# Output projection of the mixer moved from fp32 matmuls to a three-product float32r split, with new hi/lo buffers, semaphores and a reordered SBUF layout

A Trainium2 kernel in raw Bass, reviewed for correctness before it was run.

## The reference

~~~python
import math, functools
import jax, jax.numpy as jnp
from jax import lax
import numpy as np
D_MODEL = 1024
BATCH = 1
SEQ = 256
DEPTH = 1
CHUNK = 64
DN_HEADS = 8
DN_HEAD_DIM = 64
DN_WIDTH = DN_HEADS * DN_HEAD_DIM
CONV_WIDTH = 4
POOL_GROUPS = 4
POOL_WINDOWS = (2, 4, 8, 16)
POOL_WIDTH = D_MODEL // 2
POOL_GROUP_DIM = POOL_WIDTH // POOL_GROUPS
N_BRANCH = 2
IN_WIDTH = 3 * DN_WIDTH + DN_WIDTH + 2 * DN_HEADS + POOL_WIDTH + N_BRANCH * D_MODEL
N_EXPERTS = 32
TOP_K = 4
D_FF = D_MODEL
SWIGLU_LIMIT = 7.0
SWIGLU_ALPHA = 1.702
NORM_EPS = 1e-6
kernel_name = "hybrid_deltanet_pool_moe_block"
def rms_norm(x, g):
    xf = x.astype(jnp.float32)
    y = xf * lax.rsqrt(jnp.mean(xf * xf, axis=-1, keepdims=True) + NORM_EPS)
    return (y * g.astype(jnp.float32)).astype(x.dtype)
def l2_normalize(t):
    return t * lax.rsqrt(jnp.sum(t * t, axis=-1, keepdims=True) + NORM_EPS)
def causal_depthwise_conv(u, w):
    K = w.shape[0]
    L = u.shape[1]
    up = jnp.pad(u, ((0, 0), (K - 1, 0), (0, 0)))
    return sum(up[:, j:j + L] * w[j] for j in range(K))
def chunked_gated_delta_rule(q, k, v, beta, g):
    B, H, L, dk = q.shape
    dv = v.shape[-1]
    n = L // CHUNK
    rs = lambda t: t.reshape(B, H, n, CHUNK, *t.shape[3:])
    q, k, v, beta, g = rs(q), rs(k), rs(v), rs(beta), rs(g)
    G = jnp.cumsum(g, axis=-1)
    causal = jnp.tril(jnp.ones((CHUNK, CHUNK), dtype=bool))
    strict = jnp.tril(jnp.ones((CHUNK, CHUNK), dtype=bool), -1)
    decay = jnp.exp(jnp.where(causal, G[..., :, None] - G[..., None, :], -jnp.inf))
    kk = jnp.einsum('bhncd,bhned->bhnce', k, k)
    A = jnp.where(strict, beta[..., :, None] * kk * decay, 0.0)
    eye = jnp.eye(CHUNK, dtype=jnp.float32)
    T = lax.linalg.triangular_solve(eye + A, jnp.broadcast_to(eye, A.shape),
                                    left_side=True, lower=True)
    eG = jnp.exp(G)
    W = jnp.einsum('bhnce,bhned->bhncd', T, k * (beta * eG)[..., None])
    U = jnp.einsum('bhnce,bhned->bhncd', T, v * beta[..., None])
    qk = jnp.einsum('bhncd,bhned->bhnce', q, k) * decay
    qg = q * eG[..., None]
    kd = k * jnp.exp(G[..., -1:] - G)[..., None]
    glast = jnp.exp(G[..., -1])
    def step(S, inp):
        Wc, Uc, qkc, qgc, kdc, gc = inp
        v_new = Uc - jnp.einsum('bhcd,bhdv->bhcv', Wc, S)
        o = jnp.einsum('bhcd,bhdv->bhcv', qgc, S) + jnp.einsum('bhce,bhev->bhcv', qkc, v_new)
        S = S * gc[..., None, None] + jnp.einsum('bhcd,bhcv->bhdv', kdc, v_new)
        return S, o
    xs = tuple(jnp.moveaxis(t, 2, 0) for t in (W, U, qk, qg, kd, glast))
    S0 = jnp.zeros((B, H, dk, dv), jnp.float32)
    _, o = lax.scan(step, S0, xs)
    return jnp.moveaxis(o, 0, 2).reshape(B, H, L, dv)
def trailing_mean(u, w):
    L = u.shape[1]
    cs = jnp.cumsum(u.astype(jnp.float32), axis=1)
    cs = jnp.pad(cs, ((0, 0), (w, 0), (0, 0)))
    window_sum = cs[:, w:] - cs[:, :L]
    count = jnp.minimum(jnp.arange(L) + 1, w).astype(jnp.float32)
    return (window_sum / count[None, :, None]).astype(u.dtype)
def multiscale_pool(u, pool_w, pool_scale):
    B, L, _ = u.shape
    ug = u.reshape(B, L, POOL_GROUPS, POOL_GROUP_DIM)
    pooled = jnp.stack([trailing_mean(ug[:, :, i], POOL_WINDOWS[i]) for i in range(POOL_GROUPS)],
                       axis=2) - ug
    y = jnp.einsum('blgc,gcd->blgd', pooled, pool_w)
    return y.reshape(B, L, POOL_WIDTH) * pool_scale
def moe_ffn(h, w_router, b_router, w_gate_up, b_gate_up, w_down, b_down):
    B, L, D = h.shape
    t = h.reshape(B * L, D)
    logits = (t @ w_router + b_router).astype(jnp.float32)
    top_v, top_i = lax.top_k(logits, TOP_K)
    top_w = jax.nn.softmax(top_v, axis=-1)
    comb = jnp.sum(jax.nn.one_hot(top_i, N_EXPERTS, dtype=jnp.float32) * top_w[..., None],
                   axis=1).astype(h.dtype)
    y = jnp.zeros_like(t)
    for e in range(N_EXPERTS):
        gu = t @ w_gate_up[e] + b_gate_up[e]
        gate, up = gu[:, :D_FF], gu[:, D_FF:]
        gate = jnp.minimum(gate, SWIGLU_LIMIT)
        up = jnp.clip(up, -SWIGLU_LIMIT, SWIGLU_LIMIT)
        act = gate * jax.nn.sigmoid(SWIGLU_ALPHA * gate) * (up + 1.0)
        y = y + comb[:, e:e + 1] * (act @ w_down[e] + b_down[e])
    return y.reshape(B, L, D)
def setup_inputs(seed: int = 0) -> dict:
    key = jax.random.key(seed)
    ks = jax.random.split(key, 24)
    f32 = jnp.float32
    nrm = lambda k, shape, s: jax.random.normal(k, shape, f32) * s
    dt = jnp.exp(jax.random.uniform(ks[4], (DEPTH, DN_HEADS), f32,
                                    math.log(1e-3), math.log(1e-1)))
    return {
        "x": jax.random.normal(ks[0], (BATCH, SEQ, D_MODEL), f32),
        "g_mix": 1.0 + nrm(ks[1], (DEPTH, D_MODEL), 0.02),
        "w_in": nrm(ks[2], (DEPTH, D_MODEL, IN_WIDTH), D_MODEL ** -0.5),
        "conv_w": nrm(ks[3], (DEPTH, CONV_WIDTH, 3 * DN_WIDTH), CONV_WIDTH ** -0.5),
        "a_log": jnp.log(jax.random.uniform(ks[5], (DEPTH, DN_HEADS), f32, 1.0, 16.0)),
        "dt_bias": dt + jnp.log(-jnp.expm1(-dt)),
        "dn_norm": 1.0 + nrm(ks[6], (DEPTH, DN_HEAD_DIM), 0.02),
        "w_up_a": nrm(ks[7], (DEPTH, DN_WIDTH, D_MODEL), DN_WIDTH ** -0.5),
        "pool_w": nrm(ks[8], (DEPTH, POOL_GROUPS, POOL_GROUP_DIM, POOL_GROUP_DIM), POOL_GROUP_DIM ** -0.5),
        "pool_scale": 1.0 + nrm(ks[9], (DEPTH, POOL_WIDTH), 0.02),
        "w_up_b": nrm(ks[10], (DEPTH, POOL_WIDTH, D_MODEL), POOL_WIDTH ** -0.5),
        "w_out": nrm(ks[11], (DEPTH, D_MODEL, D_MODEL), D_MODEL ** -0.5),
        "g_ffn": 1.0 + nrm(ks[12], (DEPTH, D_MODEL), 0.02),
        "w_router": nrm(ks[13], (DEPTH, D_MODEL, N_EXPERTS), D_MODEL ** -0.5),
        "b_router": nrm(ks[14], (DEPTH, N_EXPERTS), 0.01),
        "w_gate_up": nrm(ks[15], (DEPTH, N_EXPERTS, D_MODEL, 2 * D_FF), D_MODEL ** -0.5),
        "b_gate_up": nrm(ks[16], (DEPTH, N_EXPERTS, 2 * D_FF), 0.01),
        "w_down": nrm(ks[17], (DEPTH, N_EXPERTS, D_FF, D_MODEL), D_FF ** -0.5),
        "b_down": nrm(ks[18], (DEPTH, N_EXPERTS, D_MODEL), 0.01),
        "g_final": 1.0 + nrm(ks[19], (D_MODEL,), 0.02),
    }
def reference(x, g_mix, w_in, conv_w, a_log, dt_bias, dn_norm, w_up_a, pool_w, pool_scale,
              w_up_b, w_out, g_ffn, w_router, b_router, w_gate_up, b_gate_up, w_down, b_down,
              g_final):
    f32 = jnp.float32
    B, L, D = x.shape
    sizes = [3 * DN_WIDTH, DN_WIDTH, DN_HEADS, DN_HEADS, POOL_WIDTH]
    split_idx = [int(s) for s in np.cumsum(sizes)]
    for l in range(DEPTH):
        h = rms_norm(x, g_mix[l])
        p = h @ w_in[l]
        qkv, z, b_raw, a_raw, u, gates = jnp.split(p, split_idx, axis=-1)
        qkv = jax.nn.silu(causal_depthwise_conv(qkv, conv_w[l]))
        q, k, v = jnp.split(qkv, 3, axis=-1)
        heads = lambda t: t.reshape(B, L, DN_HEADS, DN_HEAD_DIM).transpose(0, 2, 1, 3).astype(f32)
        q = l2_normalize(heads(q)) * (DN_HEAD_DIM ** -0.5)
        k = l2_normalize(heads(k))
        v = heads(v)
        beta = jax.nn.sigmoid(b_raw.astype(f32)).transpose(0, 2, 1)
        g = (-jnp.exp(a_log[l].astype(f32))
             * jax.nn.softplus(a_raw.astype(f32) + dt_bias[l].astype(f32))).transpose(0, 2, 1)
        o = chunked_gated_delta_rule(q, k, v, beta, g).transpose(0, 2, 1, 3)
        o = rms_norm(o, dn_norm[l]) * jax.nn.silu(z.reshape(B, L, DN_HEADS, DN_HEAD_DIM).astype(f32))
        y_a = o.reshape(B, L, DN_WIDTH).astype(x.dtype) @ w_up_a[l]
        y_b = multiscale_pool(u, pool_w[l], pool_scale[l]) @ w_up_b[l]
        gate_a, gate_b = jnp.split(jax.nn.sigmoid(gates), N_BRANCH, axis=-1)
        x = x + (gate_a * y_a + gate_b * y_b) @ w_out[l]
        x = x + moe_ffn(rms_norm(x, g_ffn[l]), w_router[l], b_router[l], w_gate_up[l],
                        b_gate_up[l], w_down[l], b_down[l])
    return rms_norm(x, g_final)
_drawn_inputs = setup_inputs
def setup_inputs(seed=0):
    import zlib
    import numpy as np
    out = dict(_drawn_inputs(seed))
    spreads = {}
    factors = {'dn_norm': 2.827,
     'b_gate_up': 8.0,
     'b_down': 24.017,
     'g_final': 23.0,
     'pool_scale': 3.717,
     'b_router': 3.071}
    for name, (base, spread) in spreads.items():
        noise = np.random.default_rng([zlib.crc32(name.encode()), seed]).standard_normal(out[name].shape)
        drawn = base * np.exp(spread * noise) if base else spread * noise
        out[name] = __import__('jax').numpy.asarray(drawn.astype(out[name].dtype))
    for name, factor in factors.items():
        out[name] = (out[name] * factor).astype(out[name].dtype)
    return out
~~~

## The kernel before

This version passed the check below.

Parts that the change does not touch are left out, as marked.

~~~python
from contextlib import ExitStack
import concourse.bass as bass
import numpy as np
from concourse import mybir
F32 = mybir.dt.float32
F32R = mybir.dt.float32r
I32 = mybir.dt.int32
ALU = mybir.AluOpType
ACT = mybir.ActivationFunctionType
AX = mybir.AxisListType
P = 128
D = 1024
L = 256
TT = L // P
KD = D // P
HEADS, HD = 8, 64
HP = HEADS // 2
C = 64
NCH = L // C
SLOTS = HP * NCH
HALF = SLOTS // 2
DN = HEADS * HD
TAPS = 4
POOLS = (2, 4, 8, 16)
UPAD = 16
E = 32
TOP_K = 4
F = D
LIMIT, ALPHA = 7.0, 1.702
EPS = 1e-6
CAP = 64
ROUNDS = L // CAP
UNIT = 2 * D
GU_UNITS = KD
WD_UNITS = F // P // 2
UNITS = GU_UNITS + WD_UNITS
RING = 16
BATCH = 4
GROUP = 4
assert GROUP * UNITS % RING == 0 and E % GROUP == 0
LEVELS = (2, 4, 8, 16, 32)
# ... lines 42 to 48 left out
NCONST = _at
# ... lines 50 to 54 left out
NPARAM = _at
MARK, GONE = -3.2e38, -3.3e38
# ... lines 57 to 87 left out
GROUPS = ([("k", K0), ("k", K0 + 256), ("q", Q0), ("q", Q0 + 256), ("v", V0), ("v", V0 + 256),
           ("u", U0), ("u", U0 + 256)] + [("gb", GB0 + 256 * i) for i in range(4)]
          + [("z", Z0), ("z", Z0 + 256)] + [("ga", GA0 + 256 * i) for i in range(4)])
W_SLOTS = 4
POOL_GROUPS = 8
WUSE = ([("in", g) for g in range(len(GROUPS))] + [("pool", 0), ("pool", 1)]
        + [("ub", i) for i in range(4)] + [("ua", i) for i in range(4)]
        + [("wo", i) for i in range(4)])
W_ON_DVE = ("ub", "ua", "wo")
def wuse(kind, i):
    n = WUSE.index((kind, i))
    dve = kind in W_ON_DVE
    return n, sum((k in W_ON_DVE) == dve for k, _ in WUSE[:n + 1])
JOBS = ([(n, h) for n in ("KT", "VT", "KK", "KQ", "AT") for h in (0, 1)]
# ... lines 102 to 108 left out
JOB = {j: n for n, j in enumerate(JOBS)}
# ... lines 110 to 146 left out
    order.append(("osum",))
    filler()
    order.append(("ospread",))
    filler(30)
    return order
ORDER = schedule()
def on_act(job):
    return job[0][0:2] in ("KT", "VT", "AT", "TN", "NT", "WT", "U", "O")
def act_number(job):
    return sum(on_act(j) for j in JOBS[:JOB[job] + 1])
def build_program(nc, x, consts, params, w_in, pool_w, w_up_a, w_up_b, w_out, w_router,
                  w_gate_up, b_gate_up, w_down, b_down, g_final, out):
    with ExitStack() as ctx:
        below = GU_UNITS * UNIT
        with nc.sbuf_tensor("below_rounded", [P, below], F32):
            with nc.sbuf_tensor("rounded", [P, WD_UNITS * UNIT + (2 + 4 + 8) * D], F32R) as rounded:
                pass
        place, used = {}, [-below]
        def sb(name, shape, dt=F32):
            place[name] = used[0]
            used[0] += -(-int(np.prod(shape[1:])) // 8) * 8
            return ctx.enter_context(nc.sbuf_tensor(name, shape, dt))
        def rounded_at(name, first, size):
            return rounded[:, place[name] + first:place[name] + first + size]
        def sem(name):
            return ctx.enter_context(nc.semaphore(name))
        ps = ctx.enter_context(nc.psum_tensor("ps", [P, 8, 512], F32))
        ring = sb("ring", [P, UNITS, UNIT])
        hT = sb("hT", [P, KD, L])
        wring = sb("wring", [P, 2, KD, 256])
        wout = sb("wout", [P, KD, D])
        cst = sb("cst", [P, NCONST])
        par = sb("par", [P, NPARAM])
        xs = sb("xs", [P, TT, D])
        mo = sb("mo", [P, 6144])
        gates = mo[:, 0:4096].rearrange("p (s k n) -> p s k n", s=2, k=KD)
        zT = mo[:, 4096:5120].rearrange("p (b n) -> p b n", b=HP)
        TTm = mo[:, 5120:6144].rearrange("p (s n) -> p s n", s=SLOTS)
        ub = sb("ub", [P, 2, 4, UPAD + L])
        wrt = sb("wrt", [P, KD, E])
        state = sb("state", [P, 3, HP, C])
        sm = sb("sm", [P, 512])
        flag = sb("flag", [1, 2], I32)
        scr = ring[:, 0:GU_UNITS, :].rearrange("p u n -> p (u n)")
        CP = 4 + L
        cpad = scr[:, 0:12 * CP].rearrange("p (b n) -> p b n", b=12)
        o = 12 * CP
        cq = scr[:, o:o + 12 * L].rearrange("p (b n) -> p b n", b=12)
        kT, qT, vT = cq[:, 0:4], cq[:, 4:8], cq[:, 8:12]
        o += 12 * L
        def slots(at):
            return scr[:, at:at + SLOTS * C].rearrange("p (s n) -> p s n", s=SLOTS)
        Kb, kd, vtok, F1, F2, A, qkT, egr = (slots(o + i * SLOTS * C) for i in range(8))
        o += 8 * SLOTS * C
        LT = [slots(o), slots(0)]
        AT, N = slots(SLOTS * C), slots(2 * SLOTS * C)
        T, ktok = (wout[:, i].rearrange("p (s n) -> p s n", s=SLOTS) for i in range(2))
        def k_rows(a):
            return a.rearrange("p (k n) -> p k n", k=KD)
        wslot = [wring[:, 0], wring[:, 1]] + [k_rows(ring[:, GU_UNITS + u, :]) for u in (1, 3)]
        w_hi = [k_rows(rounded_at("wout", i * D, 2 * D)) for i in (2, 4)]
        w_lo = [k_rows(rounded_at(name, first, 2 * D)) for name, first in (
            ("wring", 0), ("wring", 2 * D), ("ring", (GU_UNITS + 1) * UNIT),
            ("ring", (GU_UNITS + 3) * UNIT))]
        hT_hi, hT_lo = k_rows(rounded_at("hT", 0, 2 * D)), k_rows(rounded_at("ring", GU_UNITS * UNIT, 2 * D))
        h_full = k_rows(ring[:, GU_UNITS + 2, :])
        poolw = wout[:, 6, 0:4 * P].rearrange("p (g n) -> p g n", g=4)
        w_ba = k_rows(wout[:, 6, 4 * P:5 * P])
        WT, U = A, AT
        xn = cq.rearrange("p b n -> p (b n)")[:, 0:TT * D].rearrange("p (t n) -> p t n", t=TT)
        sq = TTm.rearrange("p s n -> p (s n)").rearrange("p (b n) -> p b n", b=HP)
        sg = zT[:, 0:2, :]
        zsig = F1.rearrange("p s n -> p (s n)").rearrange("p (b n) -> p b n", b=HP)
        usum = F2.rearrange("p s n -> p (s n)")[:, 0:3 * (UPAD + L)].rearrange("p (g n) -> p g n", g=3)
        gtri = ub.rearrange("p a b n -> p (a b n)")[:, 0:TT * HEADS * P].rearrange(
            "p (t h n) -> p t h n", t=TT, h=HEADS)
        oT = kT
        S, Sg, vnew = state[:, 0], state[:, 1], state[:, 2]
        upa = wring.rearrange("p s k n -> p (s k n)").rearrange("p (k n) -> p k n", k=4)
        upb = ring[:, GU_UNITS + 2:GU_UNITS + 4, :].rearrange("p u n -> p (u n)").rearrange(
            "p (k n) -> p k n", k=4)
        late_slots = wout.rearrange("p (u a) n -> p u (a n)", a=UNIT // D)
        def unit_slot(u):
            s = u % RING
# ... lines 231 to 238 left out
        NPOS = ROUNDS * E + 1
# ... lines 240 to 261 left out
        av, ab, sp_, gtok, beta_t = (sm[:, 16 + 16 * i:32 + 16 * i].rearrange("p (t h) -> p t h", t=TT)
                                     for i in range(5))
        ea = sm[:, 96:104]
        colG, colB, colL, eG, bEG, kdf, egl = (sm[:, 112 + 16 * i:128 + 16 * i] for i in range(7))
        x_landed = [sem(f"x_landed{t}") for t in range(TT)]
        tables_landed = sem("tables_landed")
        small_landed = sem("small_landed")
        w_landed = [sem(f"w_landed{s}") for s in range(W_SLOTS)]
        upa_landed, upb_landed, wout_landed = sem("upa_landed"), sem("upb_landed"), sem("wout_landed")
        late_landed = sem("late_landed")
        out_landed = sem("out_landed")
        pads_zeroed = sem("pads_zeroed")
        ss_ready, var_sqrt, rstd_ready = sem("ss_ready"), sem("var_sqrt"), sem("rstd_ready")
        h_hi_ready, h_split = sem("h_hi_ready"), sem("h_split")
        w_hi_ready, w_lo_pool, w_lo_dve = sem("w_hi_ready"), sem("w_lo_pool"), sem("w_lo_dve")
        xn_ready, xT_done, hT_ready = sem("xn_ready"), sem("xT_done"), sem("hT_ready")
        w_done, w_act, w_dve = sem("w_done"), sem("w_act"), sem("w_dve")
        conv_ready, sig_ready, silu_ready = sem("conv_ready"), sem("sig_ready"), sem("silu_ready")
        sq_ready, sumsq_done, norm_sqrt, normed = (sem("sq_ready"), sem("sumsq_done"),
                                                   sem("norm_sqrt"), sem("normed"))
        ba_done, ba_read, sp_exp, decay_act = sem("ba_done"), sem("ba_read"), sem("sp_exp"), sem("decay_act")
        g_ready, cols_done, cols_ready, cols_exp, cols_all = (sem("g_ready"), sem("cols_done"),
                                                              sem("cols_ready"), sem("cols_exp"), sem("cols_all"))
        rows_done, rows_exp, rows_diff, f_exp, f_ready = (sem("rows_done"), sem("rows_exp"),
                                                          sem("rows_diff"), sem("f_exp"), sem("f_ready"))
        dn_pe, dn_dve, dn_act = sem("dn_pe"), sem("dn_dve"), sem("dn_act")
        tok_scaled, lt_ready = sem("tok_scaled"), sem("lt_ready")
        base_ready, base_t_ready = sem("base_ready"), sem("base_t_ready")
        qg_ready, s_ready = sem("qg_ready"), sem("s_ready")
        z_ready, pooled_ready, pool_step = sem("z_ready"), sem("pooled_ready"), sem("pool_step")
        inv_ready, norms_spread, o_ready = sem("inv_ready"), sem("norms_spread"), sem("o_ready")
        mix_ready, x1_ready, xn2_ready = sem("mix_ready"), sem("x1_ready"), sem("xn2_ready")
        x2T_done, h2T_ready, logits_done = sem("x2T_done"), sem("h2T_ready"), sem("logits_done")
        soft_in, soft_exp, mask_ready, count_done, route_ready = (
# ... lines 296 to 309 left out
        def bank_q(job):
            r = JOB[job] % 3
            return [ps[0:C, 2 + 2 * r, :], ps[C:P, 3 + 2 * r, :]]
        def after_job(eng, job):
            eng.wait_ge(dn_dve, JOB[job] + 1)
            if on_act(job):
                eng.wait_ge(dn_act, act_number(job))
        def flat_banks(first, n):
            return ps[:, first:first + 2, :].rearrange("p b m -> p (b m)").rearrange(
                "p (s n) -> p s n", n=n)
        def hslots(a, h):
            return a[:, h * HALF:(h + 1) * HALF, :]
        def bc(a, n):
            return a.unsqueeze(2).to_broadcast([a.shape[0], a.shape[1], n])
        def rep(a, m):
            return a.unsqueeze(1).to_broadcast([a.shape[0], m, a.shape[1]])
        def chunk(a, n):
            return a.rearrange("p (hp n) c -> p hp n c", hp=HP)[:, :, n, :]
        def low_part(eng, g, ready):
            for b in range(2):
                eng.wait_ge(w_hi_ready, 2 * g + b + 1)
                c = slice(b * P, (b + 1) * P)
                eng.tensor_tensor(w_lo[g % W_SLOTS][:, :, c], wslot[g % W_SLOTS][:, :, c],
                                  w_hi[g % 2][:, :, c].bitcast(F32), ALU.subtract).then_inc(ready, 1)
        block = ctx.enter_context(nc.Block())
        @block.sync
        def _(sp):
            for t in range(TT):
                sp.dma_start(xs[:, t], x[t * P:(t + 1) * P, :]).then_inc(x_landed[t], 16)
            sp.dma_start(cst[:], consts).then_inc(tables_landed, 16)
            sp.dma_start(par[:], params).then_inc(tables_landed, 16)
            w_rows = w_in.rearrange("(k p) n -> p k n", p=P)
            def load_group(g):
                if g >= W_SLOTS:
                    sp.wait_ge(w_done, wuse("in", g - W_SLOTS)[0] + 1)
                col = GROUPS[g][1]
                sp.dma_start(wslot[g % W_SLOTS], w_rows[:, :, col:col + 256]).then_inc(
                    w_landed[g % W_SLOTS], 16)
            load_group(0)
            sp.dma_start(w_ba, w_rows[:, :, BA0:BA0 + 2 * HEADS]).then_inc(small_landed, 16)
# ... lines 350 to 352 left out
            for g in range(2, len(GROUPS)):
                load_group(g)
                if g == len(GROUPS) - 1:
                    sp.wait_ge(w_done, wuse("in", g - 2)[0] + 1)
                    sp.dma_start(upb, w_up_b.rearrange("(k p) n -> p k n", p=P)).then_inc(upb_landed, 16)
            def load_unit(e, u, slot):
# ... lines 359 to 366 left out
                ins.then_inc(unit_landed[slot % RING], 16)
            def load_bias(e):
                sp.dma_start(b_gu, b_gate_up[bass.ds(e, 1), :]).then_inc(bias_landed, 16)
            sp.wait_ge(w_done, wuse("pool", 1)[0] + 1)
            for a in (0, 4):
                sp.dma_start(wout[:, a:a + 4], w_out.rearrange("(k p) n -> p k n", p=P)[
                    :, a:a + 4, :]).then_inc(wout_landed, 16)
            sp.dma_start(upa, w_up_a.rearrange("(k p) n -> p k n", p=P)).then_inc(upa_landed, 16)
            sp.wait_ge(o_ready, HP)
            for u in range(GU_UNITS):
                load_unit(0, u, u)
            sp.wait_ge(w_done, wuse("ua", 3)[0] + 1)
            load_bias(0)
            sp.dma_start(b_dn, b_down).then_inc(late_landed, 16)
            sp.dma_start(gfin, g_final.to_broadcast([P, D])).then_inc(late_landed, 16)
            for u in range(GU_UNITS, UNITS):
                load_unit(0, u, u)
            sp.wait_ge(w_done, wuse("wo", 3)[0] + 1)
            for u in range(RING - UNITS):
                load_unit(1, u, UNITS + u)
            def load_expert(g, m, e, first=0):
                for u in range(first, UNITS):
                    n = UNITS * m + u
                    if u == RING - UNITS:
                        sp.wait_ge(bias_used, GROUP * g + m)
                        load_bias(e)
                    sp.wait_ge(unit_used, GROUP * UNITS * g + n - RING + 1)
                    load_unit(e, u, n)
            load_expert(0, 1, 1, RING - UNITS)
            for m in range(2, GROUP):
                load_expert(0, m, m)
            with sp.Fori(1, E // GROUP) as g:
                for m in range(GROUP):
                    load_expert(g, m, GROUP * g + m)
# ... lines 401 to 413 left out
        def _(pe):
            def bank_free(kind, i):
                n = wuse(kind, i)[0]
                if n >= 2:
                    k2, i2 = WUSE[n - 2]
                    pe.wait_ge(w_dve if k2 in W_ON_DVE else w_act, wuse(k2, i2)[1])
                return n % 2
            def project(g, b):
# ... lines 422 to 437 left out
                if b == 1:
                    mm.then_inc(w_done, 1)
            def job(name, h):
                j = JOB[(name, h)]
# ... lines 442 to 577 left out
            def up_project(kind, i, w, v):
                bank = bank_free(kind, i)
                for b in range(2):
                    m = 2 * i + b
                    for k in range(4):
                        mm = pe.matmul(ps[:, bank, b * L:(b + 1) * L], w[:, k, m * P:(m + 1) * P],
                                       v[:, k], start=k == 0, stop=k == 3)
                mm.then_inc(w_done, 1)
            for what, *which in ORDER:
                if what == "job":
# ... lines 588 to 590 left out
                elif what == "pool":
# ... lines 592 to 594 left out
                    for g in (2 * i, 2 * i + 1):
                        mm = pe.matmul(ps[:, bank, (g % 2) * L:(g % 2 + 1) * L], poolw[:, g],
                                       ub[:, 0, g, UPAD:], start=True, stop=True)
                    mm.then_inc(w_done, 1)
                elif what == "ub":
                    if which[0] == 0:
                        pe.wait_ge(upb_landed, 16)
                        pe.wait_ge(w_act, wuse("pool", 1)[1])
                    up_project("ub", which[0], upb, ub[:, 1, :, UPAD:])
                elif what == "qsum":
                    sums_of_squares(1)
                elif what == "qspread":
                    spread_norms(1)
                elif what == "ospread":
                    spread_norms(2)
                elif what == "osum":
                    sums_of_squares(2)
            pe.wait_ge(upa_landed, 16)
            pe.wait_ge(o_ready, HP)
            for i in range(4):
                up_project("ua", i, upa, zT)
            pe.wait_ge(wout_landed, 32)
            def mix_out(i):
                t, c = i // 2, i % 2
                bank = bank_free("wo", i)
                for k in range(KD):
                    pe.wait_ge(mix_ready, k // 2 + 1)
                    mm = pe.matmul(ps[:, bank, :], gates[:, 0, k, t * P:(t + 1) * P],
                                   wout[:, k, c * 512:(c + 1) * 512], start=k == 0, stop=k == KD - 1)
                mm.then_inc(w_done, 1)
            def turn(t):
                pe.wait_ge(xn2_ready, t + 1)
                for k in range(KD):
                    mm = pe.transpose(ps[:, 2 + 2 * t + k // 4, (k % 4) * P:(k % 4 + 1) * P],
                                      xn2[:, t, k * P:(k + 1) * P], ident)
                    if k % 4 == 3:
                        mm.then_inc(x2T_done, 1)
            def route(t):
                for k in range(KD):
                    if k % 4 == 0:
                        pe.wait_ge(h2T_ready, 2 * t + k // 4 + 1)
                    mm = pe.matmul(ps[:, 6 + t, 0:E], h2T[:, k, t * P:(t + 1) * P], wrt[:, k],
                                   start=k == 0, stop=k == KD - 1)
                mm.then_inc(logits_done, 1)
            mix_out(0)
# ... lines 640 to 651 left out
            pe.wait_ge(mask_ready, 2)
            pe.matmul(ps[:, 2, E:2 * E], cc("before"), mask[:, 1], start=False, stop=True).then_inc(
                count_done, 1)
            pe.matmul(ps[0:1, 3, 0:E], ones[:, 0:1], mask[:, 1], start=False, stop=True).then_inc(
                count_done, 1)
            def y(t, c):
                return ps[:, 4 + 2 * t + c, :]
            def gather(i, first=False):
                pe.wait_ge(sel_ready, i + 1)
                if first:
# ... lines 662 to 695 left out
            def wait_units(g, n, k, batch):
                if k % batch == 0:
                    for m in range(n, n + batch):
                        pe.wait_ge(unit_landed[m % RING], 16 * (GROUP * UNITS // RING * g + m // RING + 1))
            def expert(g, m, first=False, more=True):
                i = GROUP * g + m
                if not first:
                    start_gate_up(i)
                pe.wait_ge(xe_ready, i + 1)
                for k in range(GU_UNITS):
                    n = UNITS * m + k
                    wait_units(g, n, k, BATCH if more else 1)
                    for a in range(4):
                        r = slice((a % 2) * CAP, (a % 2 + 1) * CAP)
# ... lines 710 to 733 left out
                for k in range(KD):
                    n = UNITS * m + GU_UNITS + k // 2
                    if k % 2 == 0:
                        wait_units(g, n, k // 2, BATCH if more else 1)
                    half, j = k // 4, k % 4
                    lhs = actT[:, j * P + half * CAP:j * P + (half + 1) * CAP]
# ... lines 740 to 774 left out
        def _(dve):
            steps = [0]
            def step(ins):
                steps[0] += 1
                ins.then_inc(dve_step, 1)
                dve.wait_ge(dve_step, steps[0])
            def add_scaled(o_, a, s, b, o0=ALU.mult, o1=ALU.add):
                return dve.scalar_tensor_tensor(out=o_, in0=a, scalar=s, in1=b, op0=o0, op1=o1)
            dve.memset(eps_c, EPS).then_inc(zero_ready, 1)
            junk = zT.rearrange("p b n -> p (b n)")
            def square_sum(v, o_):
                return dve.tensor_tensor_reduce(out=junk[:, 0:v.shape[1]], in0=v, in1=v, scale=1.0, scalar=0.0,
                                                op0=ALU.mult, op1=ALU.add, accum_out=o_)
            def mean_square(t):
                step(square_sum(xs[:, t], ssx[:, t:t + 1]))
                dve.tensor_scalar(ssx[:, t:t + 1], ssx[:, t:t + 1], 1.0 / D, EPS, ALU.mult, ALU.add).then_inc(
                    ss_ready, 1)
            def scale_rows(n, t, o_, ready):
                dve.wait_ge(var_sqrt, n + 1)
                step(dve.reciprocal(rstd[:, t:t + 1], rstd[:, t:t + 1]))
                dve.tensor_scalar(o_[:, t], xs[:, t], rstd[:, t:t + 1], None, ALU.mult).then_inc(ready, 1)
            for t in range(TT):
                dve.wait_ge(x_landed[t], 16)
# ... lines 798 to 808 left out
            for t in range(TT):
                for h in range(2):
                    dve.wait_ge(h_hi_ready, 2 * t + h + 1)
                    part = (slice(None), slice(4 * h, 4 * h + 4), slice(t * P, (t + 1) * P))
                    dve.tensor_tensor(hT_lo[part], h_full[part], hT_hi[part].bitcast(F32),
                                      ALU.subtract).then_inc(h_split, 1)
            conv = pp("conv").rearrange("p (b j) -> p b j", b=12)
            def convolve(g):
# ... lines 817 to 858 left out
            dve.wait_ge(cols_ready, 1)
            dve.tensor_tensor(kdf, colL, colG, ALU.subtract).then_inc(cols_ready, 1)
            silu(2)
            convolve(3)
# ... lines 863 to 878 left out
            def empty(name, h):
# ... lines 880 to 918 left out
                if kind == "KQ":
                    dve.wait_ge(dn_dve, JOB[("KK", h)] + 1)
                    step(dve.tensor_tensor(hslots(T, h), hslots(A, h), rep(cc("m1"), HALF), ALU.mult))
                    dve.tensor_tensor(hslots(T, h), rep(eye, HALF), hslots(T, h), ALU.subtract).then_inc(
                        base_ready, 1)
            def gated(kind, i):
                n, count = wuse(kind, i)
                dve.wait_ge(w_done, n + 1)
                side = 1 if kind == "ub" else 0
                if i == 0:
                    dve.wait_ge(w_act, wuse("in", len(GROUPS) - 1)[1])
                v = gates[:, side, 2 * i:2 * i + 2]
                dve.tensor_tensor(v, v, ps[:, n % 2, :].rearrange("p (b n) -> p b n", b=2),
                                  ALU.mult).then_inc(w_dve, 1)
            for what, *which in ORDER:
# ... lines 934 to 939 left out
                elif (what, *which) == ("in", 14, 1):
                    dve.wait_ge(w_act, wuse("in", 13)[1])
                    dve.tensor_tensor(zT[:], zT[:], zsig, ALU.mult).then_inc(z_ready, 1)
                elif what == "qsum":
                    invert_norms(1)
                elif what == "qspread":
                    normalise(1)
                    dve.wait_ge(rows_exp, 1)
                    dve.wait_ge(normed, 2 * HP)
                    dve.tensor_tensor(egr, egr, qT.rearrange("p b (n c) -> p (b n) c", c=C),
                                      ALU.mult).then_inc(qg_ready, 1)
                elif what == "osum":
                    invert_norms(2)
                elif what == "ospread":
                    dve.wait_ge(norms_spread, 3)
                    dve.wait_ge(z_ready, 1)
                    for hp in range(HP):
                        step(add_scaled(zT[:, hp], zT[:, hp], pp("dn"), spread(2, hp), ALU.mult, ALU.mult))
                        dve.tensor_tensor(zT[:, hp], oT[:, hp], zT[:, hp], ALU.mult).then_inc(o_ready, 1)
            for i in range(4):
                gated("ua", i)
                dve.wait_ge(w_dve, wuse("ua", i)[1])
                dve.tensor_tensor(gates[:, 0, 2 * i:2 * i + 2], gates[:, 0, 2 * i:2 * i + 2],
                                  gates[:, 1, 2 * i:2 * i + 2], ALU.add).then_inc(mix_ready, 1)
            def add_mixer(i):
                t, c = i // 2, i % 2
                n, count = wuse("wo", i)
                dve.wait_ge(w_done, n + 1)
                v = xs[:, t, c * 512:(c + 1) * 512]
                dve.tensor_tensor(v, v, ps[:, n % 2, :], ALU.add).then_inc(w_dve, 1)
                dve.wait_ge(w_dve, count)
                step(square_sum(v, half_ss[:, c:c + 1]))
                if c == 1:
                    step(dve.tensor_tensor(ssx[:, t:t + 1], half_ss[:, 0:1], half_ss[:, 1:2], ALU.add))
                    dve.tensor_scalar(ssx[:, t:t + 1], ssx[:, t:t + 1], 1.0 / D, EPS, ALU.mult, ALU.add).then_inc(
                        ss_ready, 1)
            def empty_turned(t):
                for h in range(2):
                    dve.wait_ge(x2T_done, 2 * t + h + 1)
                    dve.tensor_tensor(
# ... lines 980 to 1010 left out
            for t in range(TT):
# ... lines 1012 to 1014 left out
                step(dve.max(out=top[:, t], in_=logit[:, t, 0:E]))
                dve.tensor_scalar(soft[:, t], logit[:, t, 0:E], top[:, t, 0:1], None, ALU.subtract).then_inc(soft_in, 1)
                step(dve.tensor_copy(top[:, t, TOP_K:8], rt[:, 484:488]))
                step(dve.match_replace(out=left[:, t], in_to_replace=top[:, t], in_values=logit[:, t],
# ... lines 1019 to 1050 left out
            def expert(i, more=True):
                dve.wait_ge(gathered, i + 1)
                if more:
                    build_sel(i + 1)
                dve.wait_ge(unit_used, UNITS * i + GU_UNITS)
                dve.tensor_scalar(gmin, ps[:, 0, :], LIMIT, None, ALU.min).then_inc(gmin_ready, 1)
                dve.tensor_scalar(act_t, ps[:, 1, :], LIMIT, -LIMIT, ALU.min, ALU.max).then_inc(gu_read, 1)
# ... lines 1058 to 1091 left out
        def _(act):
            fn = act.activation
            def copy(o_, i_):
                return act.copy(o_, i_)
            act.wait_ge(zero_ready, 1)
# ... lines 1097 to 1101 left out
            def high_part(g):
                if g >= 2:
                    act.wait_ge(w_done, wuse("in", g - 2)[0] + 1)
                act.wait_ge(w_landed[g % W_SLOTS], 16 * (g // W_SLOTS + 1))
                for b in range(2):
                    c = slice(b * P, (b + 1) * P)
                    copy(w_hi[g % 2][:, :, c], wslot[g % W_SLOTS][:, :, c]).then_inc(w_hi_ready, 1)
            high_part(0)
            for t in range(TT):
                for h in range(2):
                    act.wait_ge(hT_ready, 2 * t + h + 1)
                    part = (slice(None), slice(4 * h, 4 * h + 4), slice(t * P, (t + 1) * P))
                    copy(hT_hi[part], h_full[part]).then_inc(h_hi_ready, 1)
            high_part(1)
            def to_conv(g):
                act.wait_ge(w_done, g + 1)
                copy(cpad[:, 2 * g:2 * g + 2, 4:], ps[:, g % 2, :].rearrange("p (b n) -> p b n", b=2)).then_inc(
                    w_act, 1)
            def sigmoid(g):
# ... lines 1121 to 1172 left out
            for what, *which in ORDER:
# ... lines 1174 to 1187 left out
                elif what == "in" and which[1] == 1:
                    g = which[0]
                    kind = GROUPS[g][0]
                    n = wuse("in", g)[0]
                    act.wait_ge(w_done, n + 1)
                    v = ps[:, n % 2, :].rearrange("p (b n) -> p b n", b=2)
                    at = 2 * sum(k == kind for k, _ in GROUPS[:g])
# ... lines 1195 to 1205 left out
                elif what == "pool":
                    i = which[0]
                    n = wuse("pool", i)[0]
                    act.wait_ge(w_done, n + 1)
                    if i == 0:
                        act.wait_ge(pooled_ready, 4)
                    for b in range(2):
                        g = 2 * i + b
                        ins = fn(ub[:, 1, g, UPAD:], ps[:, n % 2, b * L:(b + 1) * L], ACT.Copy,
                                 scale=pp("pscale")[:, g:g + 1])
                    ins.then_inc(w_act, 1)
                elif what == "osquare":
                    act.wait_ge(dn_dve, len(JOBS))
                    act.wait_ge(dn_act, act_number(("O", NCH - 1)))
                    fn(sq, oT, ACT.Square).then_inc(sq_ready, 1)
                elif what == "qsum":
                    norm_root(1)
                elif what == "osum":
                    norm_root(2, 1.0 / HD)
            root(2, 0)
            root(3, 1)
            soft = rt[:, 224:288].rearrange("p (t e) -> p t e", t=TT)
            act.wait_ge(soft_in, TT)
            fn(soft, soft, ACT.Exp).then_inc(soft_exp, 1)
            def copy_rows(i):
                act.wait_ge(gathered, i + 1)
                copy(xrows, ps[:, 3, :]).then_inc(rows_copied, 1)
            copy_rows(0)
            act.wait_ge(combT_done, 1)
            copy(combT, ps[0:E, 6, 128:128 + L]).then_inc(combT_ready, 1)
            def expert(i, more=True):
                act.wait_ge(gmin_ready, i + 1)
                fn(sig, gmin, ACT.Sigmoid, scale=ALPHA).then_inc(gate_sig, 1)
                act.wait_ge(ct_done, i + 1)
                act.wait_ge(scattered, TT * (i + 1))
                copy(ctS, ps[:, 2, 0:L]).then_inc(ct_copied, 1)
                if more:
                    copy_rows(i + 1)
                act.wait_ge(actT_done, i + 1)
                copy(actT, ps[:, 2, :]).then_inc(actT_copied, 1)
                act.wait_ge(unit_used, UNITS * (i + 1))
                copy(outS, ps[:, 3, :]).then_inc(out_copied, 1)
            with act.Fori(0, E - 1) as i:
                expert(i)
# ... lines 1250 to 1264 left out
        @block.gpsimd
        def _(pool):
            steps = [0]
            def step(ins):
                steps[0] += 1
                ins.then_inc(pool_step, 1)
                pool.wait_ge(pool_step, steps[0])
            tt = pool.tensor_tensor
            pool.memset(cpad[:, :, 0:4], 0.0).then_inc(pads_zeroed, 1)
            for g in range(POOL_GROUPS - 1):
                low_part(pool, g, w_lo_pool)
            pool.wait_ge(tables_landed, 32)
            pool.wait_ge(f_exp, 1)
            tt(F2, F2, rep(cc("upper"), SLOTS), ALU.mult).then_inc(f_ready, 1)
            pool.wait_ge(f_exp, 2)
            step(tt(F1, F1, rep(cc("lower"), SLOTS), ALU.mult))
            tt(F1, F1, bc(colB, C), ALU.mult).then_inc(f_ready, 1)
            low_part(pool, POOL_GROUPS - 1, w_lo_pool)
            step(pool.memset(ub[:, :, :, 0:UPAD], 0.0))
            pool.wait_ge(cols_all, 1)
            def scale_tokens(h):
                for o_, src, jobname, f in ((Kb, ktok, "KT", bEG), (vtok, vtok, "VT", colB), (kd, ktok, "KT", kdf)):
                    after_job(pool, (jobname, h))
                    tt(hslots(o_, h), hslots(src, h), bc(f[:, h * HALF:(h + 1) * HALF], C), ALU.mult).then_inc(
                        tok_scaled, 1)
            for n, b in enumerate(LEVELS):
                for h in range(2):
                    if n >= 2:
                        pool.wait_ge(dn_pe, JOB[(f"M{LEVELS[n - 2]}", h)] + 1)
                    if n == 0:
                        after_job(pool, ("AT", h))
                    tt(hslots(LT[n % 2], h), hslots(AT, h), rep(cc(f"lt{b}"), HALF), ALU.mult).then_inc(lt_ready, 1)
                if n == 0:
                    for h in range(2):
                        step(tt(hslots(TTm, h), hslots(AT, h), rep(cc("m1t"), HALF), ALU.mult))
                        tt(hslots(TTm, h), rep(eye, HALF), hslots(TTm, h), ALU.subtract).then_inc(base_t_ready, 1)
                if n in (1, 2):
                    scale_tokens(n - 1)
                if n != len(LEVELS) - 1:
                    continue
                pool.wait_ge(w_act, wuse("in", 7)[1])
                after_job(pool, ("KQ", 1))
                u, s2, W = ub[:, 0], ub[:, 1], UPAD + L
                step(tt(s2[:, :, 1:], u[:, :, 1:], u[:, :, :W - 1], ALU.add))
                step(tt(usum[:, :, 3:], s2[:, 1:, 3:], s2[:, 1:, 1:W - 2], ALU.add))
                step(tt(s2[:, 2:, 7:], usum[:, 1:, 7:], usum[:, 1:, 3:W - 4], ALU.add))
                step(tt(usum[:, 2:, 15:], s2[:, 3:, 15:], s2[:, 3:, 7:W - 8], ALU.add))
                inv = cc("inv").rearrange("p (g n) -> p g n", g=4)
                for g in range(4):
                    s_ = (s2[:, 0], usum[:, 0], s2[:, 2], usum[:, 2])[g]
                    step(tt(s_[:, UPAD:2 * UPAD], s_[:, UPAD:2 * UPAD], inv[:, g], ALU.mult))
                    step(pool.tensor_scalar(s_[:, 2 * UPAD:], s_[:, 2 * UPAD:], 1.0 / POOLS[g], None, ALU.mult))
                    tt(u[:, g, UPAD:], s_[:, UPAD:], u[:, g, UPAD:], ALU.subtract).then_inc(pooled_ready, 1)
INPUTS = ("x", "consts", "params", "w_in", "pool_w", "w_up_a", "w_up_b", "w_out", "w_router",
          "w_gate_up", "b_gate_up", "w_down", "b_down", "g_final")
def kernel(**inputs):
    import concourse.bacc as bacc
    from concourse.bass_utils import run_bass_kernel_spmd
    a = {k: np.asarray(v) for k, v in inputs.items()}
    def rows(v):
        return np.broadcast_to(v.reshape(1, -1), (P, v.size))
    conv = a["conv_w"][0].T.reshape(3, HP, P, TAPS)[[1, 0, 2]].reshape(12, P, TAPS)
    parts = {
        "conv": conv.transpose(1, 0, 2).reshape(P, -1),
        "dn": np.concatenate([a["dn_norm"][0]] * 2)[:, None],
        "pscale": a["pool_scale"][0].reshape(4, P).T,
        "alog": rows(a["a_log"][0]), "dtb": rows(a["dt_bias"][0]), "brouter": rows(a["b_router"][0]),
        "gmix": a["g_mix"][0].reshape(KD, P).T, "gffn": a["g_ffn"][0].reshape(KD, P).T,
    }
    arrays = {
# ... lines 1335 to 1342 left out
    for name in INPUTS:
        v = np.ascontiguousarray(arrays[name])
        launch[f"in_{name}"] = v
        args.append(nc.dram_tensor(f"in_{name}", v.shape, mybir.dt.from_np(v.dtype), kind="ExternalInput").ap())
    out = nc.dram_tensor("out", (L, D), F32, kind="ExternalOutput").ap()
# ... lines 1348 to 1351 left out
~~~

## The change

The mixer's output projection is computed from rounded float32r operands instead of full fp32. Both `w_out` and the mixed activations are split into a high part and a remainder, and PSUM accumulates hi·hi + hi·lo + lo·hi, as the input projections already do. The high part of `w_out` borrows ring units 8 to 11, the high part of the mix borrows `hT`, and the remainders are formed in place in `wout` and `mo`. ScalarE makes the high parts while GpSimd and VectorE share the subtractions, and the loads of ring units 8 to 11 move behind the last `wo` group.

~~~diff
--- before.py
+++ after.py
@@ -158,9 +158,9 @@
                   w_gate_up, b_gate_up, w_down, b_down, g_final, out):
     with ExitStack() as ctx:
         below = GU_UNITS * UNIT
         with nc.sbuf_tensor("below_rounded", [P, below], F32):
-            with nc.sbuf_tensor("rounded", [P, WD_UNITS * UNIT + (2 + 4 + 8) * D], F32R) as rounded:
+            with nc.sbuf_tensor("rounded", [P, WD_UNITS * UNIT + (2 + 4 + 8 + 2) * D], F32R) as rounded:
                 pass
         place, used = {}, [-below]
         def sb(name, shape, dt=F32):
             place[name] = used[0]
@@ -174,12 +174,12 @@
         ring = sb("ring", [P, UNITS, UNIT])
         hT = sb("hT", [P, KD, L])
         wring = sb("wring", [P, 2, KD, 256])
         wout = sb("wout", [P, KD, D])
+        mo = sb("mo", [P, 6144])
         cst = sb("cst", [P, NCONST])
         par = sb("par", [P, NPARAM])
         xs = sb("xs", [P, TT, D])
-        mo = sb("mo", [P, 6144])
         gates = mo[:, 0:4096].rearrange("p (s k n) -> p s k n", s=2, k=KD)
         zT = mo[:, 4096:5120].rearrange("p (b n) -> p b n", b=HP)
         TTm = mo[:, 5120:6144].rearrange("p (s n) -> p s n", s=SLOTS)
         ub = sb("ub", [P, 2, 4, UPAD + L])
@@ -209,8 +209,11 @@
             ("wring", 0), ("wring", 2 * D), ("ring", (GU_UNITS + 1) * UNIT),
             ("ring", (GU_UNITS + 3) * UNIT))]
         hT_hi, hT_lo = k_rows(rounded_at("hT", 0, 2 * D)), k_rows(rounded_at("ring", GU_UNITS * UNIT, 2 * D))
         h_full = k_rows(ring[:, GU_UNITS + 2, :])
+        wout_hi = k_rows(rounded_at("ring", GU_UNITS * UNIT, KD * D))
+        wout_lo = k_rows(rounded_at("wout", 0, KD * D))
+        mix_hi, mix_lo = hT_hi, k_rows(rounded_at("mo", 0, 2 * D))
         poolw = wout[:, 6, 0:4 * P].rearrange("p (g n) -> p g n", g=4)
         w_ba = k_rows(wout[:, 6, 4 * P:5 * P])
         WT, U = A, AT
         xn = cq.rearrange("p b n -> p (b n)")[:, 0:TT * D].rearrange("p (t n) -> p t n", t=TT)
@@ -273,8 +276,10 @@
         pads_zeroed = sem("pads_zeroed")
         ss_ready, var_sqrt, rstd_ready = sem("ss_ready"), sem("var_sqrt"), sem("rstd_ready")
         h_hi_ready, h_split = sem("h_hi_ready"), sem("h_split")
         w_hi_ready, w_lo_pool, w_lo_dve = sem("w_hi_ready"), sem("w_lo_pool"), sem("w_lo_dve")
+        wout_hi_ready, wout_lo_pool, wout_lo_dve = sem("wout_hi_ready"), sem("wout_lo_pool"), sem("wout_lo_dve")
+        mix_hi_ready, mix_lo_ready = sem("mix_hi_ready"), sem("mix_lo_ready")
         xn_ready, xT_done, hT_ready = sem("xn_ready"), sem("xT_done"), sem("hT_ready")
         w_done, w_act, w_dve = sem("w_done"), sem("w_act"), sem("w_dve")
         conv_ready, sig_ready, silu_ready = sem("conv_ready"), sem("sig_ready"), sem("silu_ready")
         sq_ready, sumsq_done, norm_sqrt, normed = (sem("sq_ready"), sem("sumsq_done"),
@@ -330,8 +335,11 @@
                 eng.wait_ge(w_hi_ready, 2 * g + b + 1)
                 c = slice(b * P, (b + 1) * P)
                 eng.tensor_tensor(w_lo[g % W_SLOTS][:, :, c], wslot[g % W_SLOTS][:, :, c],
                                   w_hi[g % 2][:, :, c].bitcast(F32), ALU.subtract).then_inc(ready, 1)
+        def wout_low(eng, k, ready):
+            eng.wait_ge(wout_hi_ready, k + 1)
+            eng.tensor_tensor(wout_lo[:, k], wout[:, k], wout_hi[:, k].bitcast(F32), ALU.subtract).then_inc(ready, 1)
         block = ctx.enter_context(nc.Block())
         @block.sync
         def _(sp):
             for t in range(TT):
@@ -378,11 +386,11 @@
             sp.wait_ge(w_done, wuse("ua", 3)[0] + 1)
             load_bias(0)
             sp.dma_start(b_dn, b_down).then_inc(late_landed, 16)
             sp.dma_start(gfin, g_final.to_broadcast([P, D])).then_inc(late_landed, 16)
+            sp.wait_ge(w_done, wuse("wo", 3)[0] + 1)
             for u in range(GU_UNITS, UNITS):
                 load_unit(0, u, u)
-            sp.wait_ge(w_done, wuse("wo", 3)[0] + 1)
             for u in range(RING - UNITS):
                 load_unit(1, u, UNITS + u)
             def load_expert(g, m, e, first=0):
                 for u in range(first, UNITS):
@@ -612,16 +620,28 @@
             pe.wait_ge(upa_landed, 16)
             pe.wait_ge(o_ready, HP)
             for i in range(4):
                 up_project("ua", i, upa, zT)
-            pe.wait_ge(wout_landed, 32)
             def mix_out(i):
                 t, c = i // 2, i % 2
                 bank = bank_free("wo", i)
+                o_, rows, cols = ps[:, bank, :], slice(t * P, (t + 1) * P), slice(c * 512, (c + 1) * 512)
                 for k in range(KD):
-                    pe.wait_ge(mix_ready, k // 2 + 1)
-                    mm = pe.matmul(ps[:, bank, :], gates[:, 0, k, t * P:(t + 1) * P],
-                                   wout[:, k, c * 512:(c + 1) * 512], start=k == 0, stop=k == KD - 1)
+                    if i == 0:
+                        pe.wait_ge(mix_hi_ready, k // 2 + 1)
+                        pe.wait_ge(wout_hi_ready, k + 1)
+                    pe.matmul(o_, mix_hi[:, k, rows], wout_hi[:, k, cols], start=k == 0, stop=False)
+                for k in range(KD):
+                    if i == 0:
+                        if k < KD // 2:
+                            pe.wait_ge(wout_lo_pool, k + 1)
+                        else:
+                            pe.wait_ge(wout_lo_dve, k - KD // 2 + 1)
+                    pe.matmul(o_, mix_hi[:, k, rows], wout_lo[:, k, cols], start=False, stop=False)
+                for k in range(KD):
+                    if i == 0:
+                        pe.wait_ge(mix_lo_ready, k // 2 + 1)
+                    mm = pe.matmul(o_, mix_lo[:, k, rows], wout_hi[:, k, cols], start=False, stop=k == KD - 1)
                 mm.then_inc(w_done, 1)
             def turn(t):
                 pe.wait_ge(xn2_ready, t + 1)
                 for k in range(KD):
@@ -955,13 +975,22 @@
                     dve.wait_ge(z_ready, 1)
                     for hp in range(HP):
                         step(add_scaled(zT[:, hp], zT[:, hp], pp("dn"), spread(2, hp), ALU.mult, ALU.mult))
                         dve.tensor_tensor(zT[:, hp], oT[:, hp], zT[:, hp], ALU.mult).then_inc(o_ready, 1)
+            def mix_low(i):
+                dve.wait_ge(mix_hi_ready, i + 1)
+                c = slice(2 * i, 2 * i + 2)
+                dve.tensor_tensor(mix_lo[:, c], gates[:, 0, c], mix_hi[:, c].bitcast(F32),
+                                  ALU.subtract).then_inc(mix_lo_ready, 1)
             for i in range(4):
+                wout_low(dve, KD // 2 + i, wout_lo_dve)
                 gated("ua", i)
                 dve.wait_ge(w_dve, wuse("ua", i)[1])
                 dve.tensor_tensor(gates[:, 0, 2 * i:2 * i + 2], gates[:, 0, 2 * i:2 * i + 2],
                                   gates[:, 1, 2 * i:2 * i + 2], ALU.add).then_inc(mix_ready, 1)
+                if i:
+                    mix_low(i - 1)
+            mix_low(3)
             def add_mixer(i):
                 t, c = i // 2, i % 2
                 n, count = wuse("wo", i)
                 dve.wait_ge(w_done, n + 1)
@@ -1221,8 +1250,15 @@
                 elif what == "qsum":
                     norm_root(1)
                 elif what == "osum":
                     norm_root(2, 1.0 / HD)
+            act.wait_ge(w_done, wuse("ub", 3)[0] + 1)
+            for k in range(KD):
+                act.wait_ge(wout_landed, 16 * (k // 4 + 1))
+                copy(wout_hi[:, k], wout[:, k]).then_inc(wout_hi_ready, 1)
+            for i in range(4):
+                act.wait_ge(mix_ready, i + 1)
+                copy(mix_hi[:, 2 * i:2 * i + 2], gates[:, 0, 2 * i:2 * i + 2]).then_inc(mix_hi_ready, 1)
             root(2, 0)
             root(3, 1)
             soft = rt[:, 224:288].rearrange("p (t e) -> p t e", t=TT)
             act.wait_ge(soft_in, TT)
@@ -1314,8 +1350,10 @@
                     s_ = (s2[:, 0], usum[:, 0], s2[:, 2], usum[:, 2])[g]
                     step(tt(s_[:, UPAD:2 * UPAD], s_[:, UPAD:2 * UPAD], inv[:, g], ALU.mult))
                     step(pool.tensor_scalar(s_[:, 2 * UPAD:], s_[:, 2 * UPAD:], 1.0 / POOLS[g], None, ALU.mult))
                     tt(u[:, g, UPAD:], s_[:, UPAD:], u[:, g, UPAD:], ALU.subtract).then_inc(pooled_ready, 1)
+            for k in range(KD // 2):
+                wout_low(pool, k, wout_lo_pool)
 INPUTS = ("x", "consts", "params", "w_in", "pool_w", "w_up_a", "w_up_b", "w_out", "w_router",
           "w_gate_up", "b_gate_up", "w_down", "b_down", "g_final")
 def kernel(**inputs):
     import concourse.bacc as bacc
~~~

## The check

The check is the build for the chip, then a run in the instruction-level simulator with its race detector on. The run must end, and the outputs must be finite and agree with the reference within bounds. The ways it can end:

A. it passes
B. a data race: two accesses to the same memory (SBUF, PSUM or DRAM) that nothing orders, a PSUM bank conflict among them
C. a semaphore race: a wait that different increments can meet, or an increment or clear that is not ordered with a wait and can change what the wait sees
D. deadlock or hang: instructions wait on each other for ever, whether the build finds the cycle, the simulator stops, or the run times out
E. NaN or inf turns up in an output or on the way
F. wrong values: finite, but they differ from the reference by more than the check allows
G. a read of memory that was never written or still holds another tile's data, or an access out of bounds
H. the build refuses the kernel: no space, an operand or instruction that the hardware rules do not allow, or a check of the builder such as low-precision accumulation
I. the chip stops the program with an error

## The review, before the run

**Layout.** `ring` starts at -16384, so units 8–11 occupy 0..8192 of `rounded`. `hT` follows at 8192, `wring` at 10240, `wout` at 14336 and `mo` at 22528. `rounded` is now 8192 + 16·1024 = 24576 long, so `mix_lo` at 22528..24576 just fits. Moving `mo` ahead of `cst` makes that true. Total SBUF is unchanged.

**`wout_hi` over ring units 8–11.** Earlier tenants are `hT_lo`, `h_full`, two weight slots and `upb`. ACT first runs `act.wait_ge(w_done, wuse("ub", 3)[0] + 1)`, so every `in`, `pool` and `ub` matmul has ended. The producers of those tenants are ordered through PE. The next tenant, `load_unit(0, u, u)` for u = 8..11, now follows the wait for `wo` 3. Safe.

**In-place remainders.** `wout_low` waits for `wout_hi_ready` k+1, so ACT has read `wout[:, k]` before it is overwritten. `mix_low(i)` waits for `mix_hi_ready` i+1. That wait also orders VectorE's own earlier add, through `mix_ready` and ACT. Safe.

**Counts.** `wout_hi_ready` reaches 8, `wout_lo_pool` 4, `wout_lo_dve` 4, `mix_hi_ready` 4 and `mix_lo_ready` 4. PE's largest waits match. Waiting only for `i == 0` is enough, because PE continues in order and no `wo` group's operands change before it reads them. Each new semaphore has one incrementing engine.

**Deadlock.** VectorE's first `wout_low` needs ACT's fifth copy. That copy needs `ub` 3 and the `w_out` loads, and neither depends on `ua`. ACT's mix copies follow `mix_ready`, and `mix_low(i - 1)` follows the add of group i. SP's moved wait needs only PE. No cycle found.

**PSUM and numerics.** Each output stays in one 512-column bank. One `start` and one `stop` span 24 matmuls, and `bank_free` is unchanged. The dropped lo·lo term is negligible, and the projections use the same scheme.

**`mix_hi` in `hT`.** It is dead after the last input projection and ordered by the same `w_done` wait. The late views (`h2T`, `xn2`, `b_dn`, `gfin`) are not shown. If one of them lies in `hT` and its write touches bytes that a `mix_out` reads, with nothing ordering the two, that is a data race. This is a real but unverified risk.

**`wout_landed`: least trusted.** SP issues two loads back to back:

`for a in (0, 4): sp.dma_start(wout[:, a:a + 4], ...).then_inc(wout_landed, 16)`

Nothing waits between them. The old consumer used `pe.wait_ge(wout_landed, 32)`, which only both completions can meet. The new consumer is `act.wait_ge(wout_landed, 16 * (k // 4 + 1))`, so k = 0..3 waits for 16 while up to 32 increments are in flight.

A 128-partition load spreads over 16 DMA engines, each adding 1. Ten increments from the first load and six from the second make 16 with part of `wout[:, 0:4]` missing. The Trainium skill's "DMA: Bandwidth & Descriptors" says this directly: completion is not FIFO per issuing engine, and two in-flight DMAs sharing a semaphore can satisfy the earlier wait too soon.

The earlier `w_done` wait does not help. PE no longer waits for `wout_landed`, and reaching `ub` 3 proves nothing about the `w_out` load. Pool's remainders for k < 4 inherit the same weak ordering.

Elsewhere the kernel avoids this pattern. `x_landed` has one semaphore per tile. `w_landed` and `unit_landed` have one per slot, with reuse gated. The shown wait on `tables_landed` asks for the full 32. A detector that asks which increment meets a wait should object here. It would pass only if the detector treats loads of one queue as completing in order.

Chances: A 0.20, B 0.17, C 0.55, D 0.02, E 0.01, F 0.02, G 0.01, H 0.02, I 0.00

Forecast: C

## The result

The version failed with a semaphore race.

~~~text
SemaphoreRace: Activation (I-6294) waits for semaphore $110 wout_landed >= 16, which can be met by SP (I-94) (incremented it to 16) and also by SP (I-95) (incremented it to 32): on hardware the wait may pass after either.
~~~

## The repair

A later version passed the same check. Against the failing version:

~~~diff
--- before.py
+++ after.py
@@ -264,19 +264,20 @@
         eps_c = sm[:, 5:6]
         av, ab, sp_, gtok, beta_t = (sm[:, 16 + 16 * i:32 + 16 * i].rearrange("p (t h) -> p t h", t=TT)
                                      for i in range(5))
         ea = sm[:, 96:104]
         colG, colB, colL, eG, bEG, kdf, egl = (sm[:, 112 + 16 * i:128 + 16 * i] for i in range(7))
         x_landed = [sem(f"x_landed{t}") for t in range(TT)]
         tables_landed = sem("tables_landed")
         small_landed = sem("small_landed")
         w_landed = [sem(f"w_landed{s}") for s in range(W_SLOTS)]
-        upa_landed, upb_landed, wout_landed = sem("upa_landed"), sem("upb_landed"), sem("wout_landed")
+        upa_landed, upb_landed = sem("upa_landed"), sem("upb_landed")
+        wout_landed = [sem(f"wout_landed{h}") for h in range(2)]
         late_landed = sem("late_landed")
         out_landed = sem("out_landed")
         pads_zeroed = sem("pads_zeroed")
         ss_ready, var_sqrt, rstd_ready = sem("ss_ready"), sem("var_sqrt"), sem("rstd_ready")
         h_hi_ready, h_split = sem("h_hi_ready"), sem("h_split")
         w_hi_ready, w_lo_pool, w_lo_dve = sem("w_hi_ready"), sem("w_lo_pool"), sem("w_lo_dve")
         wout_hi_ready, wout_lo_pool, wout_lo_dve = sem("wout_hi_ready"), sem("wout_lo_pool"), sem("wout_lo_dve")
         mix_hi_ready, mix_lo_ready = sem("mix_hi_ready"), sem("mix_lo_ready")
         xn_ready, xT_done, hT_ready = sem("xn_ready"), sem("xT_done"), sem("hT_ready")
@@ -372,19 +373,19 @@
                     ins = sp.dma_start(
                         unit_slot(slot).rearrange("p (k n) -> p k n", k=2),
                         w_down[bass.ds(e, 1), k * P:(k + 2) * P, :].rearrange("a (k p) n -> p (a k) n", p=P))
                 ins.then_inc(unit_landed[slot % RING], 16)
             def load_bias(e):
                 sp.dma_start(b_gu, b_gate_up[bass.ds(e, 1), :]).then_inc(bias_landed, 16)
             sp.wait_ge(w_done, wuse("pool", 1)[0] + 1)
             for a in (0, 4):
                 sp.dma_start(wout[:, a:a + 4], w_out.rearrange("(k p) n -> p k n", p=P)[
-                    :, a:a + 4, :]).then_inc(wout_landed, 16)
+                    :, a:a + 4, :]).then_inc(wout_landed[a // 4], 16)
             sp.dma_start(upa, w_up_a.rearrange("(k p) n -> p k n", p=P)).then_inc(upa_landed, 16)
             sp.wait_ge(o_ready, HP)
             for u in range(GU_UNITS):
                 load_unit(0, u, u)
             sp.wait_ge(w_done, wuse("ua", 3)[0] + 1)
             load_bias(0)
             sp.dma_start(b_dn, b_down).then_inc(late_landed, 16)
             sp.dma_start(gfin, g_final.to_broadcast([P, D])).then_inc(late_landed, 16)
             sp.wait_ge(w_done, wuse("wo", 3)[0] + 1)
@@ -1247,19 +1248,19 @@
                     act.wait_ge(dn_dve, len(JOBS))
                     act.wait_ge(dn_act, act_number(("O", NCH - 1)))
                     fn(sq, oT, ACT.Square).then_inc(sq_ready, 1)
                 elif what == "qsum":
                     norm_root(1)
                 elif what == "osum":
                     norm_root(2, 1.0 / HD)
             act.wait_ge(w_done, wuse("ub", 3)[0] + 1)
             for k in range(KD):
-                act.wait_ge(wout_landed, 16 * (k // 4 + 1))
+                act.wait_ge(wout_landed[k // 4], 16)
                 copy(wout_hi[:, k], wout[:, k]).then_inc(wout_hi_ready, 1)
             for i in range(4):
                 act.wait_ge(mix_ready, i + 1)
                 copy(mix_hi[:, 2 * i:2 * i + 2], gates[:, 0, 2 * i:2 * i + 2]).then_inc(mix_hi_ready, 1)
             root(2, 0)
             root(3, 1)
             soft = rt[:, 224:288].rearrange("p (t e) -> p t e", t=TT)
             act.wait_ge(soft_in, TT)
             fn(soft, soft, ACT.Exp).then_inc(soft_exp, 1)
~~~

## Why

**The fault.** SP issues the two halves of `w_out` back to back on one semaphore:

`for a in (0, 4):` … `.then_inc(wout_landed, 16)`

No wait stands between the two loads. These are the only increments of `wout_landed`, so, counted in issue order, the first load (a = 0) takes the count to 16 and the second (a = 4) takes it to 32. They are SP I-94 and I-95 in the message, in that order.

Before the change the consumer was `pe.wait_ge(wout_landed, 32)`. Only both loads together can reach 32, so that wait had one meaning.

The change removed it and gave the first use of the weights to ACT:

`act.wait_ge(wout_landed, 16 * (k // 4 + 1))`

For k = 0..3 this asks for 16, and for k = 4..7 it asks for 32. The author's mapping is "16 means the first half has landed". That holds only if the first load finishes before the second contributes anything.

Nothing orders the two. Each load posts its 16 as separate increments from up to 16 DMA engines. Ten from the first load and six from the second also make 16, with part of `wout[:, 0:4]` still missing. The tool reports this at the level of whole loads: the wait for 16 "can be met by SP (I-94)" and "also by SP (I-95)".

The Activation instruction named, I-6294, is one of the four waits for 16. The message does not say which k it is. The waits for 32 need both loads and are not the complaint.

The wait just before, `act.wait_ge(w_done, wuse("ub", 3)[0] + 1)`, does not help. It proves that PE finished the `ub` group, and nothing in that group depends on the `w_out` loads.

**The repair.** Three edits work together:

- `wout_landed = [sem(f"wout_landed{h}") for h in range(2)]` makes one semaphore per half.
- `.then_inc(wout_landed[a // 4], 16)` gives each load its own.
- `act.wait_ge(wout_landed[k // 4], 16)` makes k = 0..3 wait for the first load and k = 4..7 for the second.

Each semaphore now receives 16 in all, from one load, so 16 can only mean that this load is complete. This is a cure and not a way to quiet the checker, because the wait now names the data that the copy reads. It also keeps the split, so the first four copies need not wait for the second load.

The line `upa_landed, upb_landed = sem("upa_landed"), sem("upb_landed")` only drops the old name. The repair touches nothing else, and the repaired version passed. The new SBUF order, the split products, the borrowed buffers and the moved SP wait are therefore not the cause, and this check finds no fault in them.

Waiting for 32 on every k with the single semaphore should also remove the ambiguity, at the price of starting the copies later (not run).

**Not settled.** The run does not show how often the second load would overtake the first. It does not show whether stale weights were read in the simulator either, since the report concerns ordering and not values. ACT reaches these waits after its whole `ORDER` loop, so both loads may usually have landed long before.

## On a chip

Yes, it can do harm: the wait may pass with part of `wout[:, 0:4]` not yet landed, so the rounded weights would come from old bytes, and a late write could land on top of the in-place remainder and give wrong outputs with no error. The mechanism, and stale partitions observed on trn2 when two loads in flight shared a semaphore, are in the Trainium skill's "DMA: Bandwidth & Descriptors". How likely it is in this kernel is not shown, and the long work before the wait makes it less likely.

## The review in hindsight

The review forecast the right letter and the right semaphore. The deciding step was to compare the old consumer with the new one: "which only both completions can meet", against a new wait where "k = 0..3 waits for 16 while up to 32 increments are in flight". It then tested whether an earlier wait could order the loads and rejected the `w_done` wait for a sound reason.

One step was loose. The paragraph on in-place remainders ends with "Safe" after looking, for `wout_low`, only at ACT's read against the later overwrite. The load itself also writes `wout[:, k]`, and for k < 4 that order rested on the wait in question. The review reached this only later, with "inherit the same weak ordering".

The doubt about late views in `hT` did not come true in this check: the repair leaves `mix_hi` where it was and passes. The remaining hedge, that a detector might treat loads of one queue as completing in order, is answered by the message, which accepts either load as meeting the wait.

## What to carry to other kernels

When a change replaces one wait for the total of several DMAs with waits for partial counts, check whether those DMAs can be in flight together. If they can, a partial count does not say which one has landed, or that any has landed in full, even when one engine issued them in order. Give each DMA that is waited on separately its own semaphore, or wait for the total of all the DMAs that can have incremented the shared semaphore by then; where a semaphore is reused, check the count again. Recheck the producer's `then_inc` lines whenever only the consumer's wait is edited.
